# A change to a kernel

A Trainium2 kernel in raw Bass. Each change is traced through the code before it is run; then its result is given, and at the end why.

## The inputs

From the reference program:

~~~python
D_MODEL = 2048
BATCH = 1
SEQ = 512
DEPTH = 1
DEC_BATCH = 8
DEC_SEQ = 4
PAST_LEN = 4096
PAGE_SIZE = 128
D_RNN = D_MODEL // 2
RNN_HEADS = 8
RNN_HEAD_DIM = D_RNN // RNN_HEADS
RNN_CONV_W = 4
LRU_C = 8.0
D_CONV = D_MODEL // 2
CONV_W = 31
N_KEYS = 128
N_EXPERTS = N_KEYS * N_KEYS
PEER_HEADS = 8
PEER_TOPK = 16
D_KEY = 256
D_HALF = D_KEY // 2
PEER_BLOCK = 128
EPS = 1e-6
IN_COLS = 2 * D_RNN + 2 * D_CONV + 2 * D_MODEL
kernel_name = 'hawk_conformer_peer_hybrid_step'
_drawn_inputs = setup_inputs
def setup_inputs(seed: int = 0) -> dict:
    key = jax.random.key(seed)
    ks = jax.random.split(key, 32)
    nrm = jax.random.normal
    f32 = jnp.float32
    u_lam = jax.random.uniform(ks[10], (DEPTH, D_RNN), f32, 0.9, 0.999)
    sig_lam = u_lam ** (1.0 / LRU_C)
    lam = jnp.log(sig_lam) - jnp.log1p(-sig_lam)
    return {
        'x_prompt': nrm(ks[0], (BATCH, SEQ, D_MODEL), f32),
        'x_sample': nrm(ks[1], (DEC_BATCH, DEC_SEQ, D_MODEL), f32),
        'state_rnn_conv': nrm(ks[2], (DEPTH, DEC_BATCH, RNN_CONV_W - 1, D_RNN), f32),
        'state_rnn_h': 0.5 * nrm(ks[3], (DEPTH, DEC_BATCH, D_RNN), f32),
        'state_cm_conv': 0.5 * nrm(ks[4], (DEPTH, DEC_BATCH, CONV_W - 1, D_CONV), f32),
        'g_mix': 1.0 + 0.02 * nrm(ks[5], (DEPTH, D_MODEL), f32),
        'w_in': nrm(ks[6], (DEPTH, D_MODEL, IN_COLS), f32) * D_MODEL ** -0.5,
        'w_rconv': nrm(ks[7], (DEPTH, RNN_CONV_W, D_RNN), f32) * RNN_CONV_W ** -0.5,
        'b_rconv': 0.01 * nrm(ks[8], (DEPTH, D_RNN), f32),
        'w_r': nrm(ks[9], (DEPTH, RNN_HEADS, RNN_HEAD_DIM, RNN_HEAD_DIM), f32) * RNN_HEAD_DIM ** -0.5,
        'b_r': 0.01 * nrm(ks[11], (DEPTH, D_RNN), f32),
        'w_i': nrm(ks[12], (DEPTH, RNN_HEADS, RNN_HEAD_DIM, RNN_HEAD_DIM), f32) * RNN_HEAD_DIM ** -0.5,
        'b_i': 0.01 * nrm(ks[13], (DEPTH, D_RNN), f32),
        'lam': lam,
        'w_a': nrm(ks[14], (DEPTH, D_RNN, D_MODEL), f32) * D_RNN ** -0.5,
        'w_cconv': nrm(ks[15], (DEPTH, CONV_W, D_CONV), f32) * CONV_W ** -0.5,
        'b_cconv': 0.01 * nrm(ks[16], (DEPTH, D_CONV), f32),
        'ln_g': 1.0 + 0.02 * nrm(ks[17], (DEPTH, D_CONV), f32),
        'ln_b': 0.01 * nrm(ks[18], (DEPTH, D_CONV), f32),
        'w_b': nrm(ks[19], (DEPTH, D_CONV, D_MODEL), f32) * D_CONV ** -0.5,
        'w_out': nrm(ks[20], (DEPTH, D_MODEL, D_MODEL), f32) * D_MODEL ** -0.5,
        'g_ffn': 1.0 + 0.02 * nrm(ks[21], (DEPTH, D_MODEL), f32),
        'w_q': nrm(ks[22], (DEPTH, D_MODEL, PEER_HEADS * D_KEY), f32) * D_MODEL ** -0.5,
        'keys1': nrm(ks[23], (DEPTH, PEER_HEADS, N_KEYS, D_HALF), f32) * D_HALF ** -0.5,
        'keys2': nrm(ks[24], (DEPTH, PEER_HEADS, N_KEYS, D_HALF), f32) * D_HALF ** -0.5,
        'u_tab': nrm(ks[25], (DEPTH, N_EXPERTS, D_MODEL), f32) * D_MODEL ** -0.5,
        'v_tab': 0.25 * nrm(ks[26], (DEPTH, N_EXPERTS, D_MODEL), f32),
        'g_final': 1.0 + 0.02 * nrm(ks[27], (D_MODEL,), f32),
    }
def setup_inputs(seed=0):
    import zlib
    import numpy as np
    out = dict(_drawn_inputs(seed))
    spreads = {}
    factors = {'b_r': 21.518,
     'b_i': 8.0,
     'b_cconv': 4.781,
     'ln_g': 4.267,
     'ln_b': 7.125,
     'g_ffn': 3.164,
     'g_final': 7.938}
    for name, (base, spread) in spreads.items():
        noise = np.random.default_rng([zlib.crc32(name.encode()), seed]).standard_normal(out[name].shape)
        drawn = base * np.exp(spread * noise) if base else spread * noise
        out[name] = __import__('jax').numpy.asarray(drawn.astype(out[name].dtype))
    for name, factor in factors.items():
        out[name] = (out[name] * factor).astype(out[name].dtype)
    return out
~~~

## The kernel

This version passes the check below. Parts that the changes do not touch are left out, as marked.

~~~python
import concourse.bass as bass
from concourse import mybir
from contextlib import ExitStack
F32 = mybir.dt.float32
F32R = mybir.dt.float32r
I32 = mybir.dt.int32
U32 = mybir.dt.uint32
ALU = mybir.AluOpType
ACT = mybir.ActivationFunctionType
AX = mybir.AxisListType
P = 128
D = 2048
DC = D // P
CH = 1024
CC = CH // P
TP = 512
NB, NS = 8, 4
TS = NB * NS
T = TP + TS
TH = T // 2
TX = TP + P
NT = TX // P
# ... lines 23 to 29 left out
HEADS = 8
TOPK = 16
UNITS = 4 * HEADS + 2
SLOTS = 4
EPS = 1e-6
# ... lines 35 to 61 stand in the diff
    return t == 1 and b % 2 == 0
def act_ones(t, b):
# ... lines 64 to 76 left out
def grown(n, steps, sets):
    k = sum(n >= at for at in steps)
    at = n - (steps[k - 1] if k else 0)
# ... lines 80 to 83 left out
U_SLOTS = slots_in_turn([r % 6 for r in range(ROWS_1)] + [grown(z, GROWN_Z, U_SETS) for z in range(P)])
V_SLOTS = slots_in_turn([n % 2 for n in range(ROWS_A)]
# ... lines 86 to 92 stand in the diff
PAIRS = DC // 2
PER_CHUNK = 20 + CW + 4
# ... lines 95 to 97 left out
PIECE = KP * P
R_WR, R_BR, R_BRG, R_BIG, R_LAM = 0, 4, 5, 6, 7
# ... lines 100 to 111 stand in the diff
    def mark(self, ins):
        ins.then_inc(self.sem, 1)
        self.n += 1
    def link(self, ins, alone=False):
        self.mark(ins)
        self.eng.wait_ge(self.sem, self.base + self.n)
        if alone:
            part(self.eng)
# ... lines 120 to 129 left out
def hybrid_step(nc, x_prompt, x_sample, state_rnn_conv, state_rnn_h, state_cm_conv, g_mix, w_in,
# ... lines 131 to 142 left out
    xs_rows = x_sample.rearrange("b s d -> (b s) d")
    xs_out = y_sample.rearrange("b s d -> (b s) d")
    with ExitStack() as ctx:
# ... lines 146 to 151 left out
        def region(at, n, dt=F32):
            regions.append(nc.alloc_sbuf_tensor_at(f"region{len(regions)}", [P, n], dt, offset=ARENA_AT + 4 * at))
            return regions[-1][:, :]
        o_w = 2 * DC * T
        o_2 = o_w + 8 * PIECE
        o_3 = o_2 + NT * D
        o_k = o_3 + NT * D
# ... lines 159 to 172 left out
        xp = region(DC * T, DC * T).rearrange("p (k t) -> p k t", t=T)
# ... lines 174 to 176 left out
        o_h = o_2 + 9216
        reg_h = region(o_h, 2 * CC * T + CC * E_N)
        ha = reg_h[:, 0:CC * T].rearrange("p (c t) -> p c t", t=T)
        dc = reg_h[:, CC * T:2 * CC * T].rearrange("p (c t) -> p c t", t=T)
        ex = reg_h[:, 2 * CC * T:2 * CC * T + CC * E_N].rearrange("p (c e) -> p c e", e=E_N)
        o_u = o_h + CC * T
        o_b = o_2 + 3072
# ... lines 184 to 195 stand in the diff
        v_a = [region(at, D) for at in (o_u + D, o_u + 2 * D, 4 * D, 6 * D)]
        o_s = o_u - 2 * D
        line = [region(o_s + n * D, D) for n in range(7)]
        u_b = [region(2 * D, D), region(3 * D, D), line[0], line[1], region(12 * D, D), line[2], region(D, D), region(2 * D, D),
# ... lines 200 to 202 left out
        one_b = [region(o_s + 6 * D + 1024 + 512 * n, 512).rearrange("p (n c) -> p n c", c=P) for n in range(2)]
        wx = region(4 * D, CHUNKS * P).rearrange("p (c t) -> p c t", t=P)
        wy = [region(at, HALF * P).rearrange("p (c t) -> p c t", t=P) for at in (0, 12 * D)]
# ... lines 206 to 221 stand in the diff
        reg_g = region(o_g, 1216)
        keysT = reg_k.rearrange("p (s h k) -> p s h k", s=2, h=HEADS)
# ... lines 224 to 227 left out
        at = [0]
# ... lines 229 to 235 left out
        rg, th, t1, t2, cg = (cut(T) for _ in range(5))
        assert 3072 <= at[0] - 5 * T and at[0] == 6040
        glupad = cut(816)
# ... lines 239 to 248 stand in the diff
            atm[0] += n
            return reg_m[:, atm[0] - n:atm[0]]
        w_all = cutm(UNITS * TOPK)
# ... lines 252 to 256 left out
        ident = sel[:, 0, :]
# ... lines 258 to 264 left out
        ssq, rstd, eps = small[:, 48:53], small[:, 56:61], small[:, 64:65]
# ... lines 266 to 285 left out
        ps = ctx.enter_context(nc.psum_tensor("ps", [P, 4, 1024], F32))
        halves = [ps[:, j, :].rearrange("p (a n) -> p a n", a=2)[:, :, 0:TH] for j in range(4)]
        def bank(b):
            return ps[:, b // 2, 512 * (b % 2):512 * (b % 2) + 512]
        acc = [ps[:, 2 * j:2 * j + 2, :].rearrange("p a n -> p (a n)") for j in range(2)]
# ... lines 291 to 293 left out
        ssq_ready, rms_sqrt, xn_ready = sem("ssq_ready"), sem("rms_sqrt"), sem("xn_ready")
# ... lines 295 to 301 left out
        x_again, x1_out = sem("x_again"), sem("x1_out")
# ... lines 303 to 317 left out
        a_gated, merged_ready = sem("a_gated"), sem("merged_ready")
# ... lines 319 to 321 left out
        x1_ready = [sem(f"x1_ready{j}") for j in range(2)]
# ... lines 323 to 325 left out
        s_done = [sem(f"s_done{j}") for j in range(2)]
        s_read = [sem(f"s_read{j}") for j in range(2)]
        s4_read = [sem(f"s4_read{j}") for j in range(2)]
# ... lines 329 to 338 left out
        dot_a, v_added, fold_done, fold_read = sem("dot_a"), sem("v_added"), sem("fold_done"), sem("fold_read")
# ... lines 340 to 342 left out
        diag_ready, v_used, acc_read = sem("diag_ready"), sem("v_used"), sem("acc_read")
        y_ready = sem("y_ready")
        out_p, out_a = sem("out_p"), sem("out_a")
# ... lines 346 to 356 left out
        def _(sp):
# ... lines 358 to 425 left out
            sp.dma_start(gffn[0], g_ffn.partition_broadcast(P)).then_inc(gffn_in, 16)
# ... lines 427 to 431 left out
            sp.dma_start(gffn[1], g_ffn.partition_broadcast(P)).then_inc(gffn_in, 16)
            query_weights(1)
            sp.wait_ge(q_done, 2 * HEADS + 2)
            sp.wait_ge(x1_out, 48)
            def kept_rows(t, dst, landed):
# ... lines 437 to 445 stand in the diff
            for c in range(CHUNKS):
                if c == 1:
# ... lines 448 to 456 left out
                if c == 86:
                    kept_rows(1, xf[3], xy_in)
                if c == 100:
                    sp.dma_start(gfin[1], g_final.partition_broadcast(P)).then_inc(gfin_again, 16)
# ... lines 461 to 467 stand in the diff
            step.link(nc.gpsimd.memset(ones, 1.0))
            step.link(nc.gpsimd.memset(small[:, 64:65], EPS))
            step.link(nc.gpsimd.memset(ssq, 1.0))
# ... lines 471 to 500 left out
            nc.gpsimd.memset(aa, 0.0).then_inc(const_ready, 1)
# ... lines 502 to 510 stand in the diff
                           allow_small_or_imprecise_dtypes=True).then_inc(count_ready, 1)
            def value_row(n):
                e = n if n < ROWS_A else n + ROWS_1
                s = V_SLOTS[n][0]
                gather(v_rows, v_a[s], va_landed[s], idx_all, e)
            def key_row(r):
                s = U_SLOTS[r][0]
                gather(u_rows, u_b[s], ub_landed[s], idx_all, ROWS_A + r)
            for p in range(ROWS_A + 1):
                if p < ROWS_A:
                    if p % TOPK == 0:
                        pool.wait_ge(routed, p // TOPK + 1)
                    if p >= SLOTS_U:
                        pool.wait_ge(dot_a, p - SLOTS_U + 1)
                    gather(u_rows, u_a[p % SLOTS_U], ua_landed[p % SLOTS_U], idx_all, p)
                if p - 1 in VALUE_AT:
                    v = VALUE_AT[p - 1]
                    if v >= SLOTS_V:
                        pool.wait_ge(v_added, v - SLOTS_V + 1)
                    value_row(v)
            pool.wait_ge(dot_a, ROWS_A)
            for r in range(ROWS_1):
                if r % TOPK == 0:
                    pool.wait_ge(routed, UNITS_A + r // TOPK + 1)
# ... lines 535 to 539 left out
                for m, at_row in enumerate(ROW_AT):
                    if at_row == r:
                        if m < SLOTS_V:
                            pool.wait_ge(v_added, ROWS_W)
                        else:
                            pool.wait_ge(v_used, m - SLOTS_V + 1)
                        value_row(ROWS_W + m)
            for z in range(P + V_LAG + 1):
                if z < P:
                    r = ROWS_1 + z
                    if z % TOPK == 0:
                        pool.wait_ge(routed, UNITS_A + r // TOPK + 1)
# ... lines 552 to 556 left out
                    else:
                        pool.wait_ge(v_used, ROWS_P)
# ... lines 559 to 570 left out
        def _(act):
# ... lines 572 to 586 left out
            for n, t in enumerate((NT - 1, 0, 1, 2, 3)):
# ... lines 588 to 590 left out
                nc.scalar.activation(junk[rows_t], xt[rows_t, t, :], ACT.Square,
                                     accum_out=ssq[rows_t, t:t + 1]).then_inc(ssq_ready, 1)
# ... lines 593 to 690 left out
            nc.scalar.activation(rows_out[0:E_N, :], ps[0:E_N, 3, :], ACT.Copy).then_inc(exT_read, 1)
# ... lines 692 to 715 left out
            for i in range(3, PAIRS):
# ... lines 717 to 727 stand in the diff
                widen(g, j % 2, bank(4 * (j // 2 % 2) + j % 2)).then_inc(outT_ready[j % 2], 1)
            def square_rows(g):
                for j in range(2):
# ... lines 731 to 738 stand in the diff
                act.wait_ge(ssq_ready, NT + TILES[g].stop)
                nc.scalar.activation(rstd[:, TILES[g]], ssq[:, TILES[g]], ACT.Sqrt, bias=eps, scale=1.0 / D).then_inc(rms_sqrt, 1)
                if g == 1:
                    for t in range(3):
                        act.dma_start(x1_d[t].rearrange("p (k n) -> p k n", n=P), xp[:, :, t * P:(t + 1) * P]).then_inc(x1_out, 16)
            def channels_out(g):
                for k in range(0, DC, 2):
                    act.wait_ge(xT_done, DC * (g + 1) + k + 1)
                    nc.scalar.activation(xnt(g, k), bank(4 + k % 4)[:, 0:WIDTH[g]], ACT.Copy).then_inc(xT_act, 1)
            def head(g, h):
                for j in range(2):
                    act.wait_ge(q_done, HEADS * g + h + 3)
                    act.wait_ge(s_done[j], HEADS * g + h + 1)
                    widen(g, j, bank(4 * (h % 2) + j)).then_inc(qT_ready[j], 1)
# ... lines 753 to 759 stand in the diff
                act.wait_ge(routed, u)
                if u <= UNITS_A:
                    if u < HEADS or u == UNITS_A:
                        h = u if u < HEADS else HEADS
                        for j in range(2):
                            act.wait_ge(s_read[j], h + 2)
                    else:
                        for j in range(2):
                            act.wait_ge(s4_read[j], HEADS + 1)
                    part(act)
                    nc.scalar.activation(scur, scores(u), ACT.Copy).then_inc(staged_scores, 1)
                else:
                    t, h = divmod(u - UNITS_A, HEADS)
                    act.wait_ge(spilled, 16)
                    act.dma_start(scur, sc_d.rearrange("p (k t) -> p k t", t=NBT)[:, 2 * h:2 * h + 2, t * P:(t + 1) * P]
                                  ).then_inc(scores_in, 16)
            def exponents(u):
                act.wait_ge(top_ready, u + 1)
                act.wait_ge(w_ready, u)
                nc.scalar.activation(ex16[u % 2], sv, ACT.Exp, bias=nmax, accum_out=esum[u % 2]).then_inc(exp_ready, 1)
# ... lines 780 to 783 left out
            def expert_steps(first, end):
                for p in range(first, end):
# ... lines 786 to 794 stand in the diff
                if m >= ND:
                    act.wait_ge(v_used, m - ND + 1)
                part(act)
                nc.scalar.activation(diag[:, m % ND, :], ident, ACT.Copy,
                                     scale=w_all[:, ROWS_W + m:ROWS_W + m + 1]).then_inc(diag_ready, 1)
            def turned_copy(t):
# ... lines 801 to 803 left out
                nc.scalar.activation(turned, bank(4)[:, 0:3 * P].rearrange("p (s t) -> p s t", s=3),
                                     ACT.Copy).then_inc(turn_read, 1)
# ... lines 806 to 817 left out
            def keep_weights(t, b):
                n = t * BATCHES + b
                src = bank(4 + n % 4).rearrange("p (n c) -> p c n", c=P)
                cols = slice(BATCH * b, BATCH * (b + 1))
                act.wait_ge(built, n + 1)
                if t == 0:
                    nc.scalar.activation(wx[:, :, cols], src, ACT.Copy).then_inc(kept_w, 1)
# ... lines 825 to 847 left out
            for i in range(PAIRS):
                first, end = steps_branch(i)
# ... lines 850 to 858 left out
            expert_steps(*steps_query(0))
            act.wait_ge(x1_out, 48)
            for h in range(HEADS):
# ... lines 862 to 867 stand in the diff
            def final_squares(n, t, x):
                act.wait_ge(ssq_ready, 2 * NT + n)
                nc.scalar.activation(junk_f[n >= 2], x, ACT.Square, accum_out=ssq[:, t:t + 1]).then_inc(ssq_ready, 1)
            def final_root(n, t0, t1):
                act.wait_ge(ssq_ready, 2 * NT + n)
                nc.scalar.activation(rstd[:, t0:t1], ssq[:, t0:t1], ACT.Sqrt, bias=eps, scale=1.0 / D).then_inc(rms_sqrt, 1)
            gelu_unit(UNITS_A - 1, dot_a, ROWS_A)
            act.wait_ge(q_done, 2 * HEADS + 2)
            for u in range(UNITS_B):
                for m, at_row in enumerate(ROW_AT):
                    if at_row // TOPK == u:
# ... lines 879 to 885 stand in the diff
                if u == HEADS:
# ... lines 887 to 893 stand in the diff
                    final_root(2, 0, 2)
                if u < UNITS_B - 1:
                    exponents(UNITS_A + u + 1)
# ... lines 897 to 902 left out
            act.wait_ge(v_added, ROWS_W + P)
# ... lines 904 to 906 left out
        def _(dve):
# ... lines 908 to 910 left out
            mark, link = step.mark, step.link
            stt, tt, ts_ = nc.vector.scalar_tensor_tensor, nc.vector.tensor_tensor, nc.vector.tensor_scalar
            dve.wait_ge(rms_sqrt, 1)
            link(nc.vector.reciprocal(rstd, rstd))
            for t in range(NT):
                rows_t = slice(0, TS if t == NT - 1 else P)
                ts_(xt[rows_t, t, :], xt[rows_t, t, :], rstd[rows_t, t:t + 1], None, ALU.mult).then_inc(xn_ready, 1)
# ... lines 918 to 1031 left out
            tt(xp[:, :, COLS[0]], xh_f[:, :, COLS[0]], xl_f[:, :, COLS[0]], ALU.add).then_inc(xp_ready, 1)
            long_conv(CC - 1, reg_d[:, 0:TS * CW], acc31)
            def norm_center(g):
                dve.wait_ge(mean_done, g + 1)
                ts_(t1[:, COLS[g]], bank(3)[:, 0:WIDTH[g]], -1.0 / CH, None, ALU.mult).then_inc(mean_read, 1)
                dve.wait_ge(mean_read, g + 1)
                for c in range(CC):
                    tt(dc[:, c, COLS[g]], dc[:, c, COLS[g]], t1[:, COLS[g]], ALU.add).then_inc(centered, 1)
            def norm_scale(g):
                dve.wait_ge(sd_ready, g + 1)
                link(nc.vector.reciprocal(cg[:, COLS[g]], rg[:, COLS[g]]))
                for c in range(CC):
                    tt(dc[:, c, COLS[g]], dc[:, c, COLS[g]], cg[:, COLS[g]], ALU.mult).then_inc(scaled, 1)
            def merge(g, m):
                n, row = WIDTH[g], DC * g + m
                ga_, gb_ = sg[row % 2][0][:, 0:n], sg[row % 2][1][:, 0:n]
                dve.wait_ge(sga_ready, row + 3)
                dve.wait_ge(ba_done, row - row % 2 + 3)
                tt(ga_, bank(4 * (row % 2) + 2)[:, 0:n], ga_, ALU.mult).then_inc(a_gated, 1)
# ... lines 1051 to 1057 stand in the diff
                tt(xp[:, k, COLS[1]], xh_f[:, k, COLS[1]], xl_f[:, k, COLS[1]], ALU.add).then_inc(xp_ready, 1)
            norm_scale(0)
# ... lines 1060 to 1064 left out
            norm_scale(1)
            for m in range(4, DC):
# ... lines 1067 to 1085 stand in the diff
                        stt(out=xnb[:, b, :].rearrange("p (k n) -> p k n", n=P), in0=xp[:, :, b * P:(b + 1) * P],
                            scalar=rstd[:, t:t + 1], in1=gffn[1].rearrange("p (k n) -> p k n", n=P),
                            op0=ALU.mult, op1=ALU.mult).then_inc(xn_ready, 1)
            def channels_out(g):
                for k in range(1, DC, 2):
                    dve.wait_ge(xT_done, DC * (g + 1) + k + 1)
# ... lines 1092 to 1098 stand in the diff
                        op0=ALU.mult, op1=ALU.add).then_inc(s4_read[j], 1)
            def top16(vals, spare, out_v, out_i):
# ... lines 1101 to 1106 left out
            def route(u):
                if u <= UNITS_A:
                    dve.wait_ge(staged_scores, u + 1)
                else:
                    dve.wait_ge(scores_in, 16 * (u - UNITS_A))
                for s in range(2):
                    top16(scur[:, s, :], swork[:, s, :], top[:, s, :], topi[:, s, :])
                mark(nc.vector.tensor_copy(topf, topi))
                link(tt(cand.rearrange("p (a b) -> p a b", a=TOPK),
                        top[:, 0, :].unsqueeze(2).to_broadcast([P, TOPK, TOPK]),
                        top[:, 1, :].unsqueeze(1).to_broadcast([P, TOPK, TOPK]), ALU.add))
                if u:
                    dve.wait_ge(exp_ready, u)
                top16(cand, cwork, sv, si)
                ts_(nmax, sv[:, 0:1], -1.0, None, ALU.mult).then_inc(top_ready, 1)
                mark(ts_(ab[:, 0, :], si, 4, None, ALU.logical_shift_right))
                link(ts_(ab[:, 1, :], si, 15, None, ALU.bitwise_and))
                link(nc.vector.tensor_copy(abf, ab.rearrange("p s k -> p (s k)")))
                eq3 = eq.rearrange("p (a c) -> p a c", c=TOPK)
                eq4 = eq.rearrange("p (s a c) -> p s a c", s=2, c=TOPK)
                link(tt(eq3, abf.unsqueeze(2).to_broadcast([P, 2 * TOPK, TOPK]),
                        iota_s.unsqueeze(1).to_broadcast([P, 2 * TOPK, TOPK]), ALU.is_equal))
                link(tt(eq4, eq4, topf.unsqueeze(2).to_broadcast([P, 2, TOPK, TOPK]), ALU.mult))
                link(nc.vector.tensor_reduce(ei.rearrange("p s k -> p (s k)"), eq3, AX.X, ALU.add))
                stt(out=idx_all[:, u * TOPK:(u + 1) * TOPK], in0=ei[:, 0, :], scalar=float(NK), in1=ei[:, 1, :],
                    op0=ALU.mult, op1=ALU.add).then_inc(routed, 1)
# ... lines 1133 to 1138 left out
            def dot_row(p):
                u, s = p // TOPK, p % SLOTS_U
                dve.wait_ge(ua_landed[s], 16 * (p // SLOTS_U + 1))
                stt(out=u_a[s], in0=u_a[s], scalar=1.0, in1=xn_tile(u), op0=ALU.mult, op1=ALU.mult,
                    accum_out=dots[u % 2][:, p % TOPK:p % TOPK + 1]).then_inc(dot_a, 1)
            def value_row(n, e, added, total):
                s, use = V_SLOTS[n][0:2]
                dve.wait_ge(va_landed[s], 16 * (use + 1))
                dve.wait_ge(w_ready, e // TOPK + 2)
                if added:
                    dve.wait_ge(v_added, added)
                stt(out=total, in0=v_a[s], scalar=w_all[:, e:e + 1], in1=total,
                    op0=ALU.mult, op1=ALU.add).then_inc(v_added, 1)
            def expert_steps(first, end):
                for p in range(first, end):
                    u, k = divmod(p, TOPK)
# ... lines 1155 to 1178 stand in the diff
                expert_steps(first, first + 2)
                if i:
# ... lines 1181 to 1186 left out
            for j in range(DC):
                expert_steps(*steps_out(j))
                add_rows(1, j)
# ... lines 1190 to 1197 stand in the diff
                dve.wait_ge(ub_landed[s], 16 * (n + 1))
                stt(out=u_b[s], in0=u_b[s], scalar=1.0, in1=xn_tile(UNITS_A + u), op0=ALU.mult,
                    op1=ALU.mult, accum_out=dots[u % 2][:, k:k + 1]).then_inc(dot_b, 1)
            def split_experts(t):
# ... lines 1202 to 1205 left out
                dve.wait_ge(routed, UNITS_A + HEADS * (t + 1) + 1)
# ... lines 1207 to 1210 left out
            def first_ones(t, b):
# ... lines 1212 to 1215 left out
                if on_dve(t, b):
                    tt(one_b[n % 2], count.unsqueeze(1).to_broadcast([P, BATCH, P]),
                       turned[:, 1, BATCH * b:BATCH * (b + 1)].unsqueeze(2).to_broadcast([P, BATCH, P]), ALU.is_equal)
                for q in range(BATCH):
                    col = BATCH * b + q
# ... lines 1221 to 1230 stand in the diff
                for t in range(tiles.start, tiles.stop):
                    stt(out=xf[t], in0=acc[t - 2] if t in (2, 3) else xf[t], scalar=rstd[:, t:t + 1], in1=gfin[g],
# ... lines 1233 to 1236 left out
            for j in range(2):
                dve.wait_ge(s_done[j], 2 * HEADS + 1)
            for r in range(ROWS_B):
# ... lines 1240 to 1245 left out
                for t in range(2):
                    if r == SPLIT_AT[t]:
                        split_experts(t)
# ... lines 1249 to 1256 stand in the diff
                if r == TIDY_AT:
                    dve.wait_ge(gfin_in, 16)
                    normalised(slice(0, 2), 4, 0)
# ... lines 1260 to 1273 left out
        def _(pe):
# ... lines 1275 to 1278 left out
            mm, tr = nc.tensor.matmul, nc.tensor.transpose
# ... lines 1280 to 1285 left out
            def tokens_to_channels_all():
                pe.wait_ge(xn_ready, NT)
                for k in range(DC):
# ... lines 1289 to 1294 left out
                    tr(ps[:, k % 4, TP:T], xt[0:TS, NT - 1, k * P:(k + 1) * P],
                       ident[0:TS, 0:TS]).then_inc(xT_done, 1)
                pe.wait_ge(xT_act, DC)
                pe.wait_ge(xT_dve, DC)
            def tokens_to_channels(g):
                pe.wait_ge(xn_ready, NT + TILES[g].stop)
                for k in range(DC):
# ... lines 1302 to 1312 stand in the diff
            tokens_to_channels_all()
            pe.wait_ge(cm_in, 32)
# ... lines 1315 to 1375 left out
            def xp_of(g):
                return lambda k: xp[:, k, COLS[g]]
            def ha_of(g):
                return lambda k: ha[:, k, COLS[g]]
# ... lines 1380 to 1386 stand in the diff
                return bank(n), bank(4 + n)
            def gate_a(g, i):
# ... lines 1389 to 1396 left out
            def branch_b(g, i, ready=None):
                pe.wait_ge(merged_ready, i * 2 + (DC * g + 2))
# ... lines 1399 to 1434 left out
            pe.wait_ge(merged_ready, 4)
# ... lines 1436 to 1441 left out
            pe.wait_ge(merged_ready, 6)
# ... lines 1443 to 1447 left out
            with pe.Fori(3, PAIRS) as i:
                branch_pair(0, i)
# ... lines 1450 to 1464 stand in the diff
                pe.wait_ge(sga_ready, DC * (g + 1) + 2)
                pe.wait_ge(sgb_ready, DC * (g + 1) + 2)
                for i in range(PAIRS):
# ... lines 1468 to 1471 left out
                    product_pair((bank(n), bank(n + 1)), 0, 4, USES_CC + USES_G * g + 3 * PAIRS + i, g,
                                 merged_of(g), out_used,
                                 (lambda k: (merged_ready, DC * g + k + 3)) if i == 0 else None).then_inc(out_done, 1)
# ... lines 1475 to 1489 left out
                        score(g, h - 1 + (h == 0), 1)
# ... lines 1491 to 1497 stand in the diff
            pe.wait_ge(xp_ready, 5)
            with pe.Fori(0, DC // 2) as i:
                branch_pair(1, i)
# ... lines 1501 to 1509 stand in the diff
                    last = mm(acc[0][:, b * 512:(b + 1) * 512], diag[:, m % ND, :],
                              v_a[n % SLOTS_V][:, b * 512:(b + 1) * 512], start=first, stop=last_row)
                last.then_inc(v_used, 1)
            def turn(t):
                pe.wait_ge(idx_split, t + 1)
                pe.wait_ge(w_ready, UNITS_A + HEADS * (t + 1) + 1)
# ... lines 1516 to 1519 left out
                tr(bank(4)[:, 2 * P:3 * P], w_all[:, ROWS_A + t * P:ROWS_A + (t + 1) * P], ident).then_inc(turn_done, 1)
# ... lines 1521 to 1532 left out
            for r in range(ROWS_1):
# ... lines 1534 to 1538 left out
                for b in range(BATCHES):
# ... lines 1540 to 1546 stand in the diff
                    last.then_inc(fold_done, 1)
# ... lines 1548 to 1572 left out
def kernel(**inputs):
# ... lines 1574 to 1578 left out
    for name in _INS:
        a = _np.ascontiguousarray(inputs[name])
        arrays[f"in_{name}_dram"] = a
        args.append(nc.dram_tensor(f"in_{name}_dram", a.shape, mybir.dt.from_np(a.dtype), kind="ExternalInput").ap())
    for i, shape in enumerate(_OUTS):
        args.append(nc.dram_tensor(f"out_{i}_dram", shape, F32, kind="ExternalOutput").ap())
# ... lines 1585 to 1587 left out
~~~

## The check

Each version is built for the chip and then run in the instruction-level simulator with its race detector on. The run must end, and the outputs must be finite and agree with the reference within bounds. A version can fail by a data race, a semaphore race, a deadlock, NaN or inf, wrong values, a read of memory that it has not written, or a refusal by the build. The simulator fills memory that was never written with NaN and refuses most reads of bytes that still belong to an earlier tile. The race detector takes semaphore waits and drains, with what follows from them, as order. Queue order serves between TensorE's matmuls and transposes, except in the row-tile case below; on another engine it does not order a compute instruction's write after an earlier compute instruction's read, whatever the distance. It also counts as data races, when nothing orders them, two engines on one PSUM bank and 32-partition quadrant, reads included; two matmuls from different row tiles of one tiling mode into one bank and quadrant; and two Pool instructions in which different Q7 cores both read or both write the same 16 partitions, the cores being counted from each operand's start partition. A wait on an engine's compute instruction covers its earlier compute instructions. Most reads of SBUF or PSUM bytes last written under another tensor's name are refused, padding included.

## Change 1, to the kernel above

~~~diff
--- before.py
+++ after.py
@@ -35,27 +35,28 @@
 LRU_C = 8.0
 LOW = -3.0e38
 PAIR = ((0, 1), (2, 3))
-NA, NBT = P + TS, 3 * P
-COLS = (slice(NBT, T), slice(0, NBT))
-WIDTH = (NA, NBT)
-TILES = (slice(0, 2), slice(2, 5))
+NBT = 3 * P
+WB = NBT + TS
+PA = P - TS
+COLS = (slice(WB, T), slice(0, WB))
+WIDTH = (P, WB)
+TILES = (slice(0, 1), slice(1, 5))
 UNITS_A = HEADS + 2
 UNITS_B = 3 * HEADS
 ROWS_A = UNITS_A * TOPK
-ROWS_W = 6 * TOPK
+ROWS_W = HEADS * TOPK
 ROWS_1, ROWS_B = 2 * P, 3 * P
 SLOTS_U, SLOTS_V = 3, 2
 V_LAG = TOPK + 2
-VALUE_AT = {V_LAG + v * (ROWS_A - V_LAG) // ROWS_W: v for v in range(ROWS_W)}
+VALUE_AT = {V_LAG + v: v for v in range(ROWS_W)}
 ROWS_P = ROWS_A - ROWS_W
-GROUP_P = 2 * TOPK
 ROW_AT = [m * (ROWS_1 - 2 * TOPK) // ROWS_P for m in range(ROWS_P)]
 BATCH = 4
 BATCHES = P // BATCH
 SPLIT_AT = (P + 4, ROWS_1 + 1)
 BATCH_AT = [[P + 8 + b * (P - 9) // BATCHES for b in range(BATCHES)],
             [ROWS_1 + 1 + b // 8 for b in range(BATCHES)]]
-ADD_AT = (ROW_AT[GROUP_P] + 1, ROWS_1 - 30)
+ADD_AT = ROWS_1 - 30
 FOLD_AT, TIDY_AT = ROWS_1 - 26, ROWS_1 - 10
 CHUNKS = 128
 def on_dve(t, b):
@@ -86,7 +87,8 @@
                         + [grown(v, (GROWN_Z[1] - V_LAG - 1, GROWN_Z[3] - V_LAG - 1), V_SETS) for v in range(P)])
 T_SLOTS = slots_in_turn([grown(c, (GROWN_C,), ((0, 1), (2, 0, 1))) for c in range(CHUNKS)])
 LENT = {0: 13, 1: 14}
-STEPS_NORM = (118, 121)
+STEPS_1, STEPS_2, STEPS_3 = 14, 80, 96
+STEPS_NORM = (STEPS_3, STEPS_3 + 3)
 STEPS_Q = {2: (0, 3), 3: (3, 5), 4: (5, 8), 5: (8, 10), 6: (10, 12), 7: (12, 14)}
 USES_CC = 2 * CC
 USES_G = 3 * DC // 2 + DC // 2 + HEADS
@@ -100,12 +102,13 @@
 R_WC, R_BC, R_LNG, R_LNB, R_GM = 8, 39, 40, 41, 42
 R_SRC, R_SH, R_N = 44, 68, 76
 E_RCP, E_CCP, E_HP, E_RCS, E_CCS, E_HS, E_N = 0, 3, 33, 34, 58, 90, 98
-def steps_branch(m):
-    return 14 + 21 * m // 2, 14 + 21 * (m + 1) // 2
+def steps_branch(i):
+    return STEPS_1 + (STEPS_2 - STEPS_1) * i // PAIRS, STEPS_1 + (STEPS_2 - STEPS_1) * (i + 1) // PAIRS
 def steps_out(j):
-    return 98 + 2 * min(j, 10), 98 + 2 * min(j + 1, 10)
+    return STEPS_2 + (STEPS_3 - STEPS_2) * j // DC, STEPS_2 + (STEPS_3 - STEPS_2) * (j + 1) // DC
 def steps_query(h):
-    return 121 + 39 * h // HEADS, 121 + 39 * (h + 1) // HEADS
+    first = STEPS_NORM[1]
+    return first + (ROWS_W - first) * h // HEADS, first + (ROWS_W - first) * (h + 1) // HEADS
 class Steps:
     def __init__(self, eng, sem):
         self.eng, self.sem, self.base, self.n = eng, sem, 0, 0
@@ -184,12 +187,14 @@
         xa = region(0, 2 * D).rearrange("p (t d) -> p t d", d=D)
         xna = region(2 * D, 2 * D).rearrange("p (t d) -> p t d", d=D)
         sc_s = region(4 * D, 2 * 2 * NK).rearrange("p (n s k) -> p n s k", s=2, k=NK)
-        merged = [region(2 * D, DC * NA).rearrange("p (m t) -> p m t", t=NA),
-                  region(o_b, DC * NBT).rearrange("p (m t) -> p m t", t=NBT)]
-        silu = [region(o_2 + 6040, CC * NA).rearrange("p (c t) -> p c t", t=NA),
-                region(o_2, CC * NBT).rearrange("p (c t) -> p c t", t=NBT)]
-        xnta = region(o_b, DC * NA).rearrange("p (k t) -> p k t", t=NA)
-        xntb = [region(at, CC * NBT).rearrange("p (k t) -> p k t", t=NBT) for at in (o_2, o_h)]
+        merged_a = region(2 * D, DC * P).rearrange("p (m t) -> p m t", t=P)
+        merged_b = [region(at, 12 * WB).rearrange("p (m t) -> p m t", t=WB) for at in (o_2 + CC * WB,)]
+        merged_b.append(region(3 * D, 4 * WB).rearrange("p (m t) -> p m t", t=WB))
+        silu = [region(o_2 + 6040, CC * P).rearrange("p (c t) -> p c t", t=P),
+                region(o_2, CC * WB).rearrange("p (c t) -> p c t", t=WB)]
+        xnta = region(o_2 + CC * WB, DC * P).rearrange("p (k t) -> p k t", t=P)
+        xntb = [region(o_2, 7 * WB).rearrange("p (k t) -> p k t", t=WB),
+                region(o_h, 9 * WB).rearrange("p (k t) -> p k t", t=WB)]
         xnb = region(o_b, 3 * D).rearrange("p (t d) -> p t d", d=D)
         junk_n = [region(3 * D, D), region(o_h, D)]
         u_a = [region(at, D) for at in (o_w + 4 * PIECE, o_w + 6 * PIECE, o_u)]
@@ -206,16 +211,21 @@
         xf = [xa[:, 0, :], xa[:, 1, :], region(7 * D, D), region(8 * D, D), xfz]
         junk_f, gfin = [region(14 * D, D), region(3 * D, D)], [region(13 * D, D), region(9 * D, D)]
         gffn = [region(o_u + 2 * D, D), region(o_2, D)]
-        assert o_h + 2 * D <= o_u and o_u + 3 * D <= o_k and o_b + 3 * D <= o_h
+        assert o_h + 9 * WB <= o_u and o_u + 3 * D <= o_k and o_b + 3 * D <= o_h
+        assert o_2 + 7 * WB <= o_b and o_2 + CC * WB + 12 * WB <= o_h
         assert o_w + 4 * PIECE + 2 * D <= o_2 and o_s >= o_b + 3 * D and o_s + 7 * D <= o_g
         def xn_tile(u):
             return xna[:, u >> 3, :] if u < UNITS_A else xnb[:, (u - UNITS_A) >> 3, :]
+        def merged(g, m):
+            return merged_a[:, m, :] if g == 0 else merged_b[m // 12][:, m % 12, :]
         def xnt(g, k):
-            return xnta[:, k, :] if g == 0 else xntb[k // CC][:, k % CC, :]
+            return xnta[:, k, :] if g == 0 else xntb[k // 7 > 0][:, k if k < 7 else k - 7, :]
         def scores(u):
             if HEADS <= u < UNITS_A:
                 return sc_s[:, u - HEADS]
-            t, h = (3, u) if u < HEADS else divmod(u - UNITS_A, HEADS)
+            if u < HEADS:
+                return xp[:, 2 * u:2 * u + 2, COLS[0]]
+            t, h = divmod(u - UNITS_A, HEADS)
             return xp[:, 2 * h:2 * h + 2, t * P:(t + 1) * P]
         reg_k = region(o_k, 2048)
         reg_f = region(o_f, 2 * TX)
@@ -239,10 +249,10 @@
         cmT = cut(CC * NB * (CW - 1)).rearrange("p (c e) -> p c e", c=CC)
         assert at[0] <= o_h - o_2
         o_e = o_h + 2 * CC * T + CC * E_N + 576 + TP + TS
-        spare_gate = region(o_e, NBT)
-        assert o_e + NBT <= o_k and o_u + 3 * D <= o_e
-        sg = [(reg_f[:, 0:NBT], reg_f[:, NBT:2 * NBT]), (reg_f[:, 2 * NBT:3 * NBT], spare_gate)]
-        blockT = [reg_f[:, j * NBT:(j + 1) * NBT] for j in range(2)]
+        spare_gate = region(o_e, WB)
+        assert o_e + WB <= o_k and o_u + 3 * D <= o_e
+        sg = [(reg_f[:, 0:WB], reg_f[:, WB:2 * WB]), (reg_f[:, 2 * WB:3 * WB], spare_gate)]
+        blockT = [reg_f[:, j * TP:(j + 1) * TP] for j in range(2)]
         atm = [0]
         reg_m = region(o_m, ARENA - o_m)
         def cutm(n):
@@ -437,9 +447,10 @@
                 sp.dma_start(dst, x1_d[t]).then_inc(landed, 16)
             sp.dma_start(gfin[0], g_final.partition_broadcast(P)).then_inc(gfin_in, 16)
             sp.wait_ge(y_ready, 1)
-            sp.dma_start(y_prompt[0, 3 * P:4 * P, :], xf[0]).then_inc(out_p, 16)
+            sp.dma_start(y_prompt[0, WB:TP, :], xf[0][0:PA, :]).then_inc(out_p, 16)
+            sp.dma_start(xs_out, xf[0][PA:P, :]).then_inc(out_p, 16)
             sp.wait_ge(y_ready, 2)
-            sp.dma_start(xs_out, xf[1][0:TS, :]).then_inc(out_p, 16)
+            sp.dma_start(y_prompt[0, NBT:WB, :], xf[1][0:TS, :]).then_inc(out_p, 16)
             sp.wait_ge(dot_b, ROWS_1)
             kept_rows(2, xfz, xz_in)
             sp.wait_ge(dot_b, ROWS_1 + 3)
@@ -461,7 +472,7 @@
             for n, (row, t) in enumerate(((0, 2), (P, 3), (2 * P, 4))):
                 sp.wait_ge(y_ready, n + 3)
                 sp.dma_start(y_prompt[0, row:row + P, :], xf[t]).then_inc(out_p, 16)
-            sp.wait_ge(out_p, 16 * NT)
+            sp.wait_ge(out_p, 16 * (NT + 1))
         @block.gpsimd
         def _(pool):
             step = Steps(pool, pool_step)
@@ -502,9 +513,10 @@
             for pair, n in ((1, 0), (0, 1), (1, 1), (0, 2), (1, 2)):
                 low(PAIR[pair], n)
             pool.wait_ge(xp_ready, 5)
-            pool.dma_start(xa[:, 0, :], x_prompt[0, NBT:TP, :]).then_inc(x_again, 16)
+            pool.dma_start(xa[0:PA, 0, :], x_prompt[0, WB:TP, :]).then_inc(x_again, 16)
+            pool.dma_start(xa[PA:P, 0, :], xs_rows).then_inc(x_again, 16)
             for g in range(4):
-                pool.dma_start(xa[g * TS:(g + 1) * TS, 1, :], xs_rows).then_inc(x_again, 16)
+                pool.dma_start(xa[g * TS:(g + 1) * TS, 1, :], x_prompt[0, NBT:WB, :]).then_inc(x_again, 16)
             pool.wait_ge(silu_ready, 2 * CC)
             pool.wait_ge(exT_read, 1)
             nc.gpsimd.iota(count, pattern=[[1, P]], base=0, channel_multiplier=0,
@@ -717,11 +729,11 @@
                 gates(0, i)
             def widen(g, j, src):
                 if g == 0:
-                    nc.scalar.activation(blockT[j][:, 0:P], src[:, 0:P], ACT.Copy)
-                    return nc.scalar.activation(
-                        blockT[j][:, P:2 * P].rearrange("p (g t) -> p g t", g=4),
-                        src[:, P:NA].unsqueeze(1).to_broadcast([P, 4, TS]), ACT.Copy)
-                return nc.scalar.activation(blockT[j], src[:, 0:NBT], ACT.Copy)
+                    return nc.scalar.activation(blockT[j][:, 0:P], src[:, 0:P], ACT.Copy)
+                nc.scalar.activation(blockT[j][:, 0:NBT], src[:, 0:NBT], ACT.Copy)
+                return nc.scalar.activation(
+                    blockT[j][:, NBT:TP].rearrange("p (g t) -> p g t", g=4),
+                    src[:, NBT:WB].unsqueeze(1).to_broadcast([P, 4, TS]), ACT.Copy)
             def out_block(g, j):
                 act.wait_ge(out_done, PAIRS * g + j // 2 + 3)
                 act.wait_ge(outX_done[j % 2], CC * g + j // 2 + 1)
@@ -731,8 +743,8 @@
                     act.wait_ge(x1_ready[j], CC * (g + 1) + 1)
                 for t in range(TILES[g].start, TILES[g].stop):
                     act.wait_ge(ssq_ready, NT + t)
-                    if g == 0:
-                        nc.scalar.activation(junk_n[0], xa[:, t, :], ACT.Square, accum_out=ssq[:, t:t + 1]).then_inc(ssq_ready, 1)
+                    if t < 2:
+                        nc.scalar.activation(junk_n[g], xa[:, t, :], ACT.Square, accum_out=ssq[:, t:t + 1]).then_inc(ssq_ready, 1)
                     else:
                         nc.scalar.activation(junk_n[1].rearrange("p (k n) -> p k n", n=P), xp[:, :, (t - 2) * P:(t - 1) * P],
                                              ACT.Square, accum_out=ssq[:, t:t + 1]).then_inc(ssq_ready, 1)
@@ -753,7 +765,7 @@
                 for j in range(2):
                     act.wait_ge(s_done[j], HEADS * g + h + 2)
                     if g == 0:
-                        nc.scalar.activation(xp[:, 2 * h + j, NBT:TP], bank(2 + j)[:, 0:P], ACT.Copy).then_inc(s_read[j], 1)
+                        nc.scalar.activation(xp[:, 2 * h + j, COLS[0]], bank(2 + j)[:, 0:P], ACT.Copy).then_inc(s_read[j], 1)
                     else:
                         nc.scalar.activation(xp[:, 2 * h + j, 0:NBT], bank(2 + j)[:, 0:NBT], ACT.Copy).then_inc(s_read[j], 1)
             def stage_scores(u):
@@ -786,9 +798,9 @@
                     u, k = divmod(p, TOPK)
                     if k == 0 and 0 < u <= UNITS_A:
                         gelu_unit(u - 1, dot_a, p)
-                    if k == 3 and u < UNITS_A:
+                    if k == 3 and u + 1 != HEADS:
                         stage_scores(u + 1)
-                    if k == 9 and u < UNITS_A:
+                    if k == 9 and u + 1 != HEADS:
                         exponents(u + 1)
             def diagonal(m):
                 act.wait_ge(w_ready, (ROWS_W + m) // TOPK + 2)
@@ -862,6 +874,9 @@
                 head(1, h)
                 if h < HEADS - 1:
                     expert_steps(*steps_query(h + 1))
+            stage_scores(HEADS)
+            exponents(HEADS)
+            expert_steps(ROWS_W, ROWS_A)
             for j in range(2):
                 act.wait_ge(s_read[j], 2 * HEADS + 1)
             act.dma_start(sc_d.rearrange("p (k t) -> p k t", t=NBT), xp[:, :, 0:NBT]).then_inc(spilled, 16)
@@ -879,7 +894,7 @@
                         diagonal(m)
                 if u == 2 * HEADS:
                     turned_copy(1)
-                    act.wait_ge(out_p, 32)
+                    act.wait_ge(out_p, 48)
                     build(1, list(range(BATCHES)))
                 if u < UNITS_B - 1:
                     stage_scores(UNITS_A + u + 1)
@@ -887,7 +902,8 @@
                     turned_copy(0)
                 build(0, [b for b in range(BATCHES) if BATCH_AT[0][b] // TOPK == u])
                 if u == TIDY_AT // TOPK - 1:
-                    act.wait_ge(acc_read, 2)
+                    act.wait_ge(acc_read, 1)
+                    act.wait_ge(v_added, ROWS_W)
                     act.wait_ge(fold_read, 1)
                     for t in range(2):
                         final_squares(t, t, xf[t])
@@ -1051,7 +1067,7 @@
                 dve.wait_ge(sgb_ready, row + 3)
                 dve.wait_ge(bb_done, row - row % 2 + 3)
                 link(tt(gb_, bank(4 * (row % 2) + 3)[:, 0:n], gb_, ALU.mult))
-                tt(merged[g][:, m, :], ga_, gb_, ALU.add).then_inc(merged_ready, 1)
+                tt(merged(g, m), ga_, gb_, ALU.add).then_inc(merged_ready, 1)
             norm_center(0)
             for q in range(4):
                 k = slice(4 * q, 4 * q + 4)
@@ -1067,19 +1083,19 @@
                 merge(0, m)
             def add_rows(g, j):
                 dve.wait_ge(outX_done[j % 2], CC * g + j // 2 + 2)
+                col = xa[:, g, j * P:(j + 1) * P]
                 if g == 0:
-                    col = xa[:, :, j * P:(j + 1) * P]
-                    tt(col, col, bank(2 + j % 2)[:, 0:2 * P].rearrange("p (t n) -> p t n", n=P),
-                       ALU.add).then_inc(x1_ready[j % 2], 1)
+                    tt(col, col, bank(2 + j % 2)[:, 0:P], ALU.add).then_inc(x1_ready[j % 2], 1)
                 else:
+                    mark(tt(col, col, bank(2 + j % 2)[:, NBT:TP], ALU.add))
                     tt(xp[:, j, 0:NBT], xp[:, j, 0:NBT], bank(2 + j % 2)[:, 0:NBT], ALU.add).then_inc(x1_ready[j % 2], 1)
             def normalise_rows(g):
                 dve.wait_ge(rms_sqrt, 2 + g)
                 link(nc.vector.reciprocal(rstd[:, TILES[g]], rstd[:, TILES[g]]))
                 dve.wait_ge(gffn_in, 16 * (g + 1))
                 for t in range(TILES[g].start, TILES[g].stop):
-                    if g == 0:
-                        stt(out=xna[:, t, :], in0=xa[:, t, :], scalar=rstd[:, t:t + 1], in1=gffn[0],
+                    if t < 2:
+                        stt(out=xna[:, t, :], in0=xa[:, t, :], scalar=rstd[:, t:t + 1], in1=gffn[g],
                             op0=ALU.mult, op1=ALU.mult).then_inc(xn_ready, 1)
                     else:
                         b = t - 2
@@ -1092,7 +1108,7 @@
                     nc.vector.tensor_copy(xnt(g, k), bank(4 + k % 4)[:, 0:WIDTH[g]]).then_inc(xT_dve, 1)
             def fifth_tile(h):
                 for j in range(2):
-                    dve.wait_ge(s_done[j], h + 2)
+                    dve.wait_ge(s_done[j], HEADS + h + 2)
                     dve.wait_ge(s4_read[j], h + 1)
                     own = sc_s[:, h % 2, j, :]
                     stt(out=own, in0=bank(6 + j)[:, 0:P], scalar=mask[:, h // 2:h // 2 + 1], in1=own,
@@ -1155,24 +1171,19 @@
                     dot_row(p)
                     if k == 1 and u:
                         expert_weights(u - 1)
-                    if k == 3:
+                    if k == 3 and u + 1 != HEADS:
                         route(u + 1)
                     if p in VALUE_AT:
                         v = VALUE_AT[p]
                         value_row(v, v, v, xf[0])
-            dve.wait_ge(x_again, 16 * 5)
+            dve.wait_ge(x_again, 16 * 6)
             for j in range(DC):
                 add_rows(0, j)
             normalise_rows(0)
             channels_out(0)
             link(nc.vector.memset(sc_s, 0.0))
-            fifth_tile(0)
             route(0)
-            link(nc.vector.memset(xa[TS:2 * TS, 1, :], 0.0))
-            link(nc.vector.memset(xa[2 * TS:4 * TS, 1, :], 0.0))
-            fifth_tile(1)
             for h in range(2, HEADS):
-                fifth_tile(h)
                 expert_steps(*STEPS_Q[h])
             for i in range(PAIRS):
                 first, end = steps_branch(i)
@@ -1190,8 +1201,13 @@
             expert_steps(*STEPS_NORM)
             normalise_rows(1)
             channels_out(1)
+            link(nc.vector.memset(xa[TS:2 * TS, 1, :], 0.0))
+            link(nc.vector.memset(xa[2 * TS:4 * TS, 1, :], 0.0))
             for h in range(HEADS):
                 expert_steps(*steps_query(h))
+                fifth_tile(h)
+            route(HEADS)
+            expert_steps(ROWS_W, ROWS_A)
             def dot(r):
                 u, k = divmod(r, TOPK)
                 s, n = U_SLOTS[r][0:2]
@@ -1221,10 +1237,9 @@
                     last = ts_(one_a[n % 2][:, q, :], count, turned[:, 0, col:col + 1], turned[:, 2, col:col + 1],
                                ALU.is_equal, ALU.mult)
                 last.then_inc(a_ones, 1)
-            def add_group(n):
-                dve.wait_ge(v_used, (GROUP_P, ROWS_P)[n])
-                dve.wait_ge(v_added, ROWS_W)
-                tt(xf[n], xf[n], acc[0], ALU.add).then_inc(acc_read, 1)
+            def add_group():
+                dve.wait_ge(v_used, ROWS_P)
+                tt(xf[1], xf[1], acc[0], ALU.add).then_inc(acc_read, 1)
             def normalised(tiles, n, g):
                 dve.wait_ge(rms_sqrt, n)
                 link(nc.vector.reciprocal(rstd[:, tiles], rstd[:, tiles]))
@@ -1249,8 +1264,8 @@
                     for b in range(BATCHES):
                         if BATCH_AT[t][b] == r:
                             first_ones(t, b)
-                    if r == ADD_AT[t]:
-                        add_group(t)
+                if r == ADD_AT:
+                    add_group()
                 if r == FOLD_AT:
                     dve.wait_ge(fold_done, 1)
                     nc.vector.tensor_copy(xf[1][0:TS, :], acc[0][0:TS, :]).then_inc(fold_read, 1)
@@ -1302,11 +1317,11 @@
                     if k >= 4:
                         pe.wait_ge(xT_dve if k % 2 else xT_act, DC + CC * g + (k - 4) // 2 + 1)
                     if g == 0:
-                        tr(bank(4 + k % 4)[:, 0:P], xna[:, 0, k * P:(k + 1) * P], ident)
-                        last = tr(bank(4 + k % 4)[:, P:NA], xna[0:TS, 1, k * P:(k + 1) * P], ident[0:TS, 0:TS])
+                        last = tr(bank(4 + k % 4)[:, 0:P], xna[:, 0, k * P:(k + 1) * P], ident)
                     else:
                         for t in range(3):
-                            last = tr(bank(4 + k % 4)[:, t * P:(t + 1) * P], xnb[:, t, k * P:(k + 1) * P], ident)
+                            tr(bank(4 + k % 4)[:, t * P:(t + 1) * P], xnb[:, t, k * P:(k + 1) * P], ident)
+                        last = tr(bank(4 + k % 4)[:, NBT:WB], xna[0:TS, 1, k * P:(k + 1) * P], ident[0:TS, 0:TS])
                     last.then_inc(xT_done, 1)
                 pe.wait_ge(xT_act, DC + CC * (g + 1))
                 pe.wait_ge(xT_dve, DC + CC * (g + 1))
@@ -1380,7 +1395,7 @@
             def silu_of(g):
                 return lambda k: silu[g][:, k, :]
             def merged_of(g):
-                return lambda k: merged[g][:, k, :]
+                return lambda k: merged(g, k)
             def xnt_of(g):
                 return lambda k: xnt(g, k)
             def banks(n):
@@ -1450,15 +1465,15 @@
             def back_to_tokens(g, j):
                 pe.wait_ge(outT_ready[j % 2], CC * g + j // 2 + 2)
                 pe.wait_ge(x1_ready[j % 2], CC * g + j // 2 + 1)
-                for t in range(2 + g):
+                for t in range(1 + 3 * g):
                     last = tr(bank(2 + j % 2)[:, t * P:(t + 1) * P], blockT[j % 2][:, t * P:(t + 1) * P], ident)
                 last.then_inc(outX_done[j % 2], 1)
             def score(g, h, j):
                 pe.wait_ge(qT_ready[j], HEADS * g + h + 2)
                 pe.wait_ge(s_read[j], HEADS * g + h + 1)
-                pe.wait_ge(s4_read[j], (h if g == 0 else HEADS) + 1)
-                for t in range(2 + g):
-                    out = bank(6 + j)[:, 0:P] if g == 0 and t == 1 else bank(2 + j)[:, t * P:(t + 1) * P]
+                pe.wait_ge(s4_read[j], h * g + 1)
+                for t in range(1 + 3 * g):
+                    out = bank(6 + j)[:, 0:P] if t == 3 else bank(2 + j)[:, t * P:(t + 1) * P]
                     last = mm(out, blockT[j][:, t * P:(t + 1) * P], keysT[:, j, h, :], start=True, stop=True)
                 last.then_inc(s_done[j], 1)
             def second_half(g):
@@ -1491,7 +1506,7 @@
                 score(g, HEADS - 1, 0)
                 score(g, HEADS - 1, 1)
                 for j in range(2):
-                    pe.wait_ge(s4_read[j], HEADS + 1)
+                    pe.wait_ge(s4_read[j], HEADS * g + 1)
                     pe.wait_ge(s_read[j], HEADS * (g + 1) + 1)
                     pe.wait_ge(qT_ready[j], HEADS * (g + 1) + 1)
             second_half(0)
@@ -1501,9 +1516,7 @@
             second_half(1)
             def value_row(m):
                 n = ROWS_W + m
-                first, last_row = m in (0, GROUP_P), m in (GROUP_P - 1, ROWS_P - 1)
-                if m == GROUP_P:
-                    pe.wait_ge(acc_read, 1)
+                first, last_row = m == 0, m == ROWS_P - 1
                 pe.wait_ge(diag_ready, m + 1)
                 pe.wait_ge(va_landed[n % SLOTS_V], 16 * (n // SLOTS_V + 1))
                 for b in range(4):
@@ -1540,7 +1553,7 @@
                     if BATCH_AT[0][b] == r:
                         batch(0, b)
                 if r == FOLD_AT - 3:
-                    pe.wait_ge(acc_read, 2)
+                    pe.wait_ge(acc_read, 1)
                     for b in range(4):
                         last = mm(acc[0][0:TS, b * 512:(b + 1) * 512], sel[:, 1, 0:TS], xf[1][:, b * 512:(b + 1) * 512],
                                   start=True, stop=True)
~~~

### Trace

1. The diff, in order.
- Constants: WB=416, PA=96, COLS=(416:544, 0:416), WIDTH=(128,416), TILES=(0:1, 1:5), ROWS_W=128, ROWS_P=32, VALUE_AT={18+v: v}, ADD_AT=226; GROUP_P is gone.
- Step tables: branch 14..80, out 80..96, norm 96..99, query 99..128.
- Regions: merged, silu, xnta, xntb, spare_gate, sg, blockT and `scores`.
- SP: the outputs of xf[0] and xf[1]; out_p total 96.
- Pool: six x_again DMAs.
- ACT: widen, squares, score copies to xp COLS[0], staging of unit 8 after the heads, out_p 48, acc_read 1.
- DVE: merge target, add_rows, normalise_rows, fifth_tile moved to g=1, route(8) moved out of `expert_steps`, a single add_group.
- PE: transposes, back_to_tokens, score, value_row, fold wait.

2. Space. o_h = o_2+9216, o_u = o_h+4352, o_k = o_2+20480 = o_h+11264.
- xntb[1] ends at o_h+3744, below o_u. xntb[0] ends at o_2+2912, below o_b = o_2+3072.
- merged_b[0] covers o_2+3328..8320, below o_h.
- o_e = o_h+8704+784+576+544 = o_h+10608, and adding 416 gives 11024, below o_k. Also o_u+3D = o_h+10496, below o_e.
- sg needs 3*416 = 1248 and blockT needs 1024, out of 1280.
All asserts hold.

3. Does silu[1], now 8*416 = 3328 words from o_2, hit live data? The five T cuts begin at 6040-2720 = 3320, so the last 8 words of chunk 7 fall on rg columns 0:8. `reciprocal(cg[:, COLS[g]], rg[:, COLS[g]])` reads them, and chunk 7 of silu depends on the `scaled` increments that follow it. The lines that write silu are left out, so no finding rests here.

4. Does blockT[1] at 512:1024 race with sg[1][0] at 832:1248? The first out_block waits out_done, whose product consumed merged rows up to 15, so the merges had read sg. The next half's gate copies follow PE products issued after the last score, and TensorE completes matmuls in program order. Closed.

5. Row counts. Pool makes 2+4 = 6 x_again DMAs, and DVE waits 16*6. xn_ready rises by 1 in g=0 and 4 in g=1, and PE waits NT+1 and NT+5. SP makes 2+1+3 = 6 output DMAs and waits 16*(5+1). ACT's wait of 48 covers the three DMAs from xf[0] and xf[1]. These agree.

6. PSUM. `for t in range(1 + 3 * g)` gives 4*128 = 512 columns in back_to_tokens, one full bank. In score, t=3 goes to bank 6+j, and fifth_tile(h) waits s_done HEADS+h+2. PE's `s4_read, h * g + 1` needs fifth_tile(h-1). DVE issues fifth_tile(h) after `expert_steps(*steps_query(h))`, so those steps must run without anything that comes after the heads.

7. add_rows(1) has two DVE reads of one bank, and only the second increments x1_ready. A wait on it covers the earlier one. The later memset of xa[32:128,1] follows DVE waits on xT_done in channels_out(1), which PE reaches only after xn_ready, so the normalising read is ordered before it. Closed.

8. The expert schedule on DVE. For p=127, u=7 and k=15: dot_row(127), then `v = VALUE_AT[p]` gives v = 109, so `value_row(109, 109, 109, xf[0])`. Its slot is 109 % 2 = 1 and its use is 54. The line `dve.wait_ge(va_landed[s], 16 * (use + 1))` needs 880. Weights are no obstacle: w_ready 109//16+2 = 8 comes from expert_weights(6) at p=113.

Which DVE call contains p=127? steps_query(7) = (99+29*7//8, 99+29) = (124, 128). It does.

9. Pool for the same rows. In iteration p the order is: wait routed if p%16 == 0, gather key row p, then `if p - 1 in VALUE_AT` gather the value row. First trip: value 0 is gathered at p=19. A middle trip: value 60 is DVE's at p=78 and Pool's at p=79, with no routed wait between. At a boundary such as DVE p=63 (v=45), Pool's iteration is p=64, which first waits routed 5. That needs route(4), which DVE ran at p=51 (u=3, k=3). It passes.

At the boundary p=128, Pool must first pass `pool.wait_ge(routed, p // TOPK + 1)`, that is routed >= 9. Only then does it gather value 109.

10. Who supplies the ninth `routed`? Each route(u) increments once, at its last stt. There is no initial increment: Pool's wait for 1 at p=0 and ACT's `act.wait_ge(routed, u)` at u=1 both match route(0). route(0) to route(7) give 8; route(7) is at p=99. The ninth is route(8). The changed line `if k == 3 and u + 1 != HEADS` suppresses it at p=115, and `route(HEADS)` now stands after the whole h loop, hence after p=127.

11. Can value 109 land another way? Slot 1 before it holds n = 1, 3, ..., 107, which is 54 gathers, so va_landed[1] stops at 864. Pool's other calls of value_row come after the p loop. Therefore DVE at p=127 waits for 880, which needs Pool past its wait for routed 9. That needs route(8), which sits behind p=127 in DVE's in-order stream. The cycle has two members and does not depend on timing.

Could DVE stop short of this? The dots up to 127 need routed 8 and dot_a p-2, both met. The old code ran route(8) at p=115, before p=127, so this cycle is new.

12. The rest, briefly. On ACT, stage_scores(8) waits for fifth_tile(7), which also sits after p=127 and so never runs. ACT and PE then stall behind the same cycle. The PE value rows (ROW_AT = 7m, last 217, before 226) and the fold wait on acc_read 1 are consistent but are not reached.

13. Weighing. Regions, counts and bank use close where printed; the rg overlap is at most open. The Pool/DVE cycle at row 128 is certain on every schedule: DVE waits for value row 109, Pool waits for routed 9, and route(8) stands behind DVE's wait. The forecast is a deadlock.

Verdict before the run: it deadlocks (chance of passing: 3 in 100).

### Result

The version deadlocked.

~~~text
DeadlockException: Deadlock detected!
simulate(): machine quiescent with 5 timeline(s) still parked — deadlock:
  Core 0: PL waits for DVE, DVE waits for PL.
  The program has branches, so an instruction said to be still to come may never run.
  Core 0: PL is stuck at I-2280 (EventSemaphore, just before kernel.py:502): routed (Sem242) is 8 and must be >= 9. DVE I-9657 (TensorScalarPtr, kernel.py:1147) would add 1, but comes 42 instructions after I-9593, where DVE is stuck; 25 more instructions would add to it.
  Core 0: DVE is stuck at I-9593 (EventSemaphore, just before kernel.py:1166): va_landed1 (Sem201) is 864 and must be >= 880. PL I-2288 (DMACopy, kernel.py:502) would add 16, but comes 5 instructions after I-2280, where PL is stuck; 62 more instructions would add to it.
  Core 0: ACT is stuck at I-6195 (EventSemaphore, just before kernel.py:782): s4_read0 (Sem194) is 8 and must be >= 9. DVE I-9597 (TensorScalarPtr, kernel.py:1114) would add 1, but comes 3 instructions after I-9593, where DVE is stuck.
  Core 0: PE is stuck at I-16038 (EventSemaphore, just after kernel.py:1477): s4_read0 (Sem194) is 8 and must be >= 9. DVE I-9597 (TensorScalarPtr, kernel.py:1114) would add 1, but comes 3 instructions after I-9593, where DVE is stuck.
  Core 0: SP is stuck at I-737 (DMACopy, kernel.py:450): y_ready (Sem249) is 0 and must be >= 1. DVE I-11599 (TensorScalarPtr, kernel.py:1247) would add 1, but comes 1236 instructions after I-9593, where DVE is stuck; 4 more instructions would add to it.
~~~

## Trying a fix

Steps 9 to 11 found this fault. PL at I-2280 is Pool's row 128, with `routed` 8 of 9; DVE at I-9593 is row 127, with `va_landed1` 864 of 880. ACT and PE wait on `s4_read0`, 8 of 9, behind DVE. Gathering value 109 before Pool's `routed` wait breaks the cycle.

~~~diff
--- before.py
+++ after.py
@@ -530,4 +530,9 @@
                 gather(u_rows, u_b[s], ub_landed[s], idx_all, ROWS_A + r)
             for p in range(ROWS_A + 1):
+                if p - 1 in VALUE_AT:
+                    v = VALUE_AT[p - 1]
+                    if v >= SLOTS_V:
+                        pool.wait_ge(v_added, v - SLOTS_V + 1)
+                    value_row(v)
                 if p < ROWS_A:
                     if p % TOPK == 0:
@@ -536,9 +541,4 @@
                         pool.wait_ge(dot_a, p - SLOTS_U + 1)
                     gather(u_rows, u_a[p % SLOTS_U], ua_landed[p % SLOTS_U], idx_all, p)
-                if p - 1 in VALUE_AT:
-                    v = VALUE_AT[p - 1]
-                    if v >= SLOTS_V:
-                        pool.wait_ge(v_added, v - SLOTS_V + 1)
-                    value_row(v)
             pool.wait_ge(dot_a, ROWS_A)
             for r in range(ROWS_1):
~~~

Value 109 now needs only `v_added` 108, which DVE supplies at row 125. DVE then finishes row 127, `fifth_tile(7)` brings `s4_read` to 9, unit 8 is staged and `route(HEADS)` supplies the ninth `routed`. Every gather keeps its slot wait and its count. The risk is a fault that the stall hid: the final adds, the spill or a reused region behind left-out lines. The printed counts there agree, so a pass is likelier than not. Chance of passing: 80 in 100.

The patched version passed the check.

The run confirms that the deadlock is gone and shows no second fault; the patched version was not run on a chip. The patch cures the cycle and keeps every part of the change. It orders more than the fault needs: the gather of key row p now stands behind the value gather's `v_added` wait, so in these iterations it also waits for DVE's value row at p - 3, although row 128 alone needed the new order.

## Why change 1 failed

A feed must not wait for a count that its consumer's engine produces only after the operation that needs the feed. Before the change, `if k == 3:` ran unit 8's route at p = 115, ahead of row 127, which protected the order.

The cycle lies in the program's own semaphore waits, so a chip would hang too (not run). The Trainium skill's page "Debugging Trainium Hangs" lists an unsatisfiable set of semaphore waits as a cause of kernel hangs.

The trace in hindsight. Steps 8 to 11 decided it; they hold, as does step 12's stall of ACT and PE.

Step 3 stayed open: silu[1] ends at 3328 while the T cuts begin at 3320, an 8-word overlap, with the silu writes left out. The patched version keeps that overlap and passes, so the check finds no fault in it; the order itself is not printed. Step 4 rested partly on left-out waits before the gate copies, and the patched version keeps that reuse too.

To carry over. When a change moves the producer of a count to a later place in one engine's program, take each operation that now runs ahead of it and check that whatever feeds that operation is not queued, on another engine, behind a wait for the moved count. Here the last operation ahead of `route(HEADS)` is `fifth_tile(7)`, while the blocked one is the value row of row 127 before it. Run the block boundary by hand, especially where the feeding engine lags by one iteration.
